# Two-layer trunk: gated delta net, then gated sliding-window attention

A Trainium2 kernel in raw Bass, and a series of changes to it. Each change is traced through the code, then its result is given.

The kernel runs a gated delta net layer and then a gated sliding-window attention layer, each closed by an output projection, a residual and a layer norm (`out_stage(0)`, `out_stage(1)`). Each large projection is split: ACT copies an operand to a float32r high part, DVE or Pool subtracts to get the low part, and PE sums three matmul passes in PSUM. The attention layer is a loop over 16 pairs of units, in which PE, ACT and DVE also compute one gate group per pass in PSUM bank 0. SP loads the eight output-weight slices through a small ring in SBUF, and the last pass of the loop already prepares the first slices of the second output stage. All order between engines comes from explicit semaphores such as `ohi`, `olo`, `wohi`, `wolo`, `z_group` and `z_t`, and tiles of different phases lie over the same SBUF bytes.

## The kernel

This version passes the check below. Parts that the changes do not touch are left out, as marked.

~~~python
from contextlib import ExitStack
import numpy as np
import concourse.bass as bass
from concourse import mybir
F32 = mybir.dt.float32
F32R = mybir.dt.float32r
ALU = mybir.AluOpType
ACT = mybir.ActivationFunctionType
P = 128
SEQ = 1024
DM = 1024
NT = SEQ // P
NK = DM // P
HALF = 512
ALPHA = float(4 ** 0.25)
EPS = 1e-6
LN_EPS = 1e-5
NEG = -1e30
GH = 8
CONV_K = 4
QKV_TILES = 3 * GH
TILES = QKV_TILES + GH
GDN_IN = 4112
GATE_COL = 128 * TILES
QKV_GROUPS = 2 * QKV_TILES
SH = 16
HD = 64
KVH = 2
SWA_Z0 = 1280
SCALE = HD ** -0.5
UNITS = SH // 4 * NT
WR = 9
SLICES = 2 * NK
TOKEN_BANKS = (0, 1, 6, 7)
LOGIT_BANKS = ((2, 3), (1, 4))
GATE_BANK, VALUE_BANK, PROB_BANK = 0, 5, 6
PAIRS = UNITS // 2
PASSES = 3
GROUP = NK * PASSES
STEP = 3
AT_ROOTS, AT_SCALE, AT_OUT = 0.1277, 0.1535, 0.215
AT_VALUES = 0.2498
AT_TOKEN = (0.2269, 0.2663)
AT_MATRIX, AT_MATRIX_STEP = 0.2837, 0.0233
AT_BLOCKS, AT_INVERSE, AT_INVERSE_STEP = 0.4843, 0.504, 0.0197
AT_SCAN, AT_SCAN_STEP = 0.5696, 0.0238
LAST_BLOCKS, LAST_INVERSE, LAST_SCAN, LAST_SCAN_STEP = 0.2209, 0.3486, 0.4255, 0.0229
GATE_FROM = 18
GATE_SPLIT = 10
OUT_BANKS = (0, 2, 4, 0, 2, 0, 2, 0)
EARLY, EARLY_OUT = (3, 1), (3, 3)
OUT_RING = (2, 3)
def slices_before(n, refill):
    if n < 2:
        return (2 * n, 2 * n + 1)
    if n < WR - 2:
        return (n + 2,)
    return range(WR, SLICES) if n == refill else ()
LAG_SCALAR = {"end": 1.7, "piece": 5.5, "A": 1.6, "B": 0.3, "M": 3.0, "T": 0.6, "L": 6.3}
LAG_VECTOR = {"piece": 0.9, "A": 0.1, "C": 0, "M": 0.8, "T": 1.9, "L": 7.5}
def plan(p, lag):
# ... lines 62 to 71 left out
    for i, g in enumerate(groups):
        t0 = GROUP * i
        for q in range(0, GROUP, STEP):
            events.append((t0 + q, 0, ("mm", g, q)))
        end = t0 + GROUP - 0.5
        events.append((end, 1, ("end", g, 0)))
        if g % 2 == 0 and g // 2 + 1 < TILES:
            events.append((t0 + 6.6, 1, ("weights", g // 2 + 1, 0)))
            if g // 2 + 2 < TILES:
                events.append((t0 + 15.9, 1, ("fetch", g // 2 + 2, 0)))
        if g % 2 == 0 and g // 2 + 1 < TILES:
            events.append((t0 + 6.8, 1, ("low", g // 2 + 1, 0)))
        for k in range(CONV_K if g < QKV_GROUPS else 2):
            if g < last:
# ... lines 86 to 116 left out
PLANS, SCALAR_PLANS, VECTOR_PLANS = ([plan(p, lag) for p in range(GH + 3)] for lag in ({}, LAG_SCALAR, LAG_VECTOR))
class Link:
    def __init__(self, eng, sem):
        self.eng, self.sem, self.n = eng, sem, 0
    def next(self, ins):
        ins.then_inc(self.sem, 1)
        self.n += 1
    def wait(self):
        self.eng.wait_ge(self.sem, self.n)
def hybrid_trunk(nc, x, a_w_in, a_conv, a_a_log, a_dt_bias, a_norm_g, a_w_out, b_w_in, b_sinks, b_w_out,
# ... lines 127 to 130 left out
    blocks_in = nc.dram_tensor("blocks_in", [2, NT * 4, 32, 32], F32).ap()
    gc_rows = nc.dram_tensor("gc_rows", [16, HALF], F32).ap()
    gc_heads = gc_rows.rearrange("(h a) (c j) -> h (a c) j", a=2, c=4)
    blocks_out = nc.dram_tensor("blocks_out", [2, NT * 4, 32, 32], F32).ap()
    ctx = ExitStack()
    with ctx:
        def sem(name):
            return ctx.enter_context(nc.semaphore(name))
        taken = [0]
        def sbuf(stack, name, shape, dt=F32):
            taken[0] += -(-4 * int(np.prod(shape[1:])) // 32) * 32
            return stack.enter_context(nc.sbuf_tensor(name, shape, dt))
        ps = ctx.enter_context(nc.psum_tensor("ps", [P, 8, HALF], F32))
# ... lines 144 to 150 left out
        def ring_buffers(slots, odd):
            for i in slots:
                qT[i] = sbuf(st, f"qT{i}", [P, SEQ])
                kT[i] = sbuf(st, f"kT{i}", [P, SEQ])
            nT[odd] = sbuf(st, f"nT{odd}", [P, NT, P])
        def chunk_buffers(odd):
            k_dec[odd] = sbuf(st, f"k_dec{odd}", [P, NT, P])
            v_tok[odd] = sbuf(st, f"v_tok{odd}", [P, NT, P])
            aT[odd] = sbuf(st, f"aT{odd}", [P, NT, P])
# ... lines 160 to 216 left out
        taken[0] = after_projection
        stz = ExitStack()
        z_hi, z_lo = [None] * 2, [None] * 2
        z_hi[1] = sbuf(stz, "z_hi1", [P, NK, P], F32R)
# ... lines 221 to 224 left out
        sm = {n: sbuf(stz, "sm_" + n, [P, 2, 4]) for n in ("max", "neg", "sum", "off", "sink", "den", "rden")}
        room1 = sbuf(stz, "room1", [P, (raw_at - 12 * DM - taken[0]) // 4])
        zg = sbuf(stz, "zg", [P, 3, SEQ])
        z_lo[0] = sbuf(stz, "z_lo0", [P, NK, P], F32R)
        room2 = sbuf(stz, "room2", [P, (spare_at - taken[0]) // 4])
        z_raw = sbuf(stz, "z_raw", [P, NK, P])
        z_hi[0] = sbuf(stz, "z_hi0", [P, NK, P], F32R)
        logit_far = sbuf(stz, "logit_far", [P, 2, 4, 2 * P])
        logit = [(logit_far, logit_near)[u // 2][:, u % 2] for u in range(4)]
        stz.close()
        st1.close()
        st.close()
        taken[0] = 0
        st = ExitStack()
        lng = sbuf(st, "lng", [P, DM])
        lnb = sbuf(st, "lnb", [P, DM])
        xres = sbuf(st, "xres", [P, 2, DM])
        yr = sbuf(st, "yr", [P, 2, DM])
        kv_hi = sbuf(st, "kv_hi", [P, NK, 2 * P], F32R)
        wo_hi, wo_lo = [None] * NK, [None] * NK
        for k in range(1, NK):
            wo_hi[k] = sbuf(st, f"wo_hi{k}", [P, DM], F32R)
        for k in range(1, NK):
            wo_lo[k] = sbuf(st, f"wo_lo{k}", [P, DM], F32R)
        stats = sbuf(st, "stats", [P, 2, 2, 6])
        mv = sbuf(st, "mv", [P, 2, 4])
        third = ExitStack()
        beside = sbuf(third, "beside", [P, 96])
        wo_third = sbuf(third, "wo_third", [P, DM])
        third.close()
        taken[0] -= 4 * (96 + DM)
        ws_raw = sbuf(st, "ws_raw", [P, 2, HALF])
        gap = sbuf(st, "gap", [P, (spare_at - taken[0]) // 4])
        wo_raw = sbuf(st, "wo_raw", [P, 2, DM])
        wo_hi[0] = sbuf(st, "wo_hi0", [P, DM], F32R)
        wo_lo[0] = sbuf(st, "wo_lo0", [P, DM], F32R)
        out_raw = [[wo_raw[:, 0, :], wo_raw[:, 1, :]] for _ in range(2)]
        out_raw[1].append(wo_third[:, :])
        st.close()
        s_const = sem("s_const")
        s_x = [sem(f"s_x{t}") for t in range(NT)]
        s_small = sem("s_small")
        s_xtr = sem("s_xtr")
        s_xhi = sem("s_xhi")
        s_xlo = sem("s_xlo")
        s_ctr = sem("s_ctr")
        s_cw = sem("s_cw")
# ... lines 272 to 330 left out
        s_ot = sem("s_ot")
        s_otev = sem("s_otev")
        L = []
        for i in range(2):
            L.append({n: sem(f"l{i}_{n}") for n in
                      ("ohi", "olo", "wohi", "wolo", "y", "params", "yev", "st", "sqrt", "dve", "ln",
                       "xtr", "xhi", "xlo")})
            L[i]["x"] = [sem(f"l{i}_x{j}") for j in range(2)]
            L[i]["o"] = [sem(f"l{i}_o{j}") for j in range(2)]
            L[i]["wr"] = [sem(f"l{i}_wr{j}") for j in range(OUT_RING[i])]
        q_c = sem("q_const")
        q_small = sem("q_small")
        q_kvraw = sem("q_kvraw")
        q_kvhi = sem("q_kvhi")
        q_kvlo = sem("q_kvlo")
        q_slice = sem("q_slice")
        q_raw = [sem(f"q_raw{i}") for i in range(2)]
        q_hi = sem("q_hi")
        q_lo = sem("q_lo")
# ... lines 350 to 353 left out
        q_tev = sem("q_tev")
        z_rawd = sem("z_rawd")
        z_his = sem("z_his")
        z_los = sem("z_los")
        z_group = sem("z_group")
        z_th = sem("z_th")
        z_t = sem("z_t")
        s_s = sem("s_s")
        s_logit = sem("s_logit")
        z_slice = sem("z_slice")
        s_neg = sem("s_neg")
        s_e = sem("s_e")
        s_norm = sem("s_norm")
        s_pt = sem("s_pt")
        s_pe0 = sem("s_pe0")
        s_pe1 = sem("s_pe1")
        s_pv = sem("s_pv")
        s_ob = sem("s_ob")
        s_bg = sem("s_bg")
# ... lines 373 to 376 left out
        def bank_free(eng, g):
            if g < 0:
                eng.wait_ge(s_gev, g + 3)
            elif g < QKV_GROUPS:
                eng.wait_ge(s_evac, g + 1)
            else:
                eng.wait_ge(s_zt, g - QKV_GROUPS + 1)
        def channel_tile(w):
            return (w % 3) * GH + w // 3 if w < QKV_TILES else w
        @block.sync
        def _(sp):
# ... lines 388 to 392 left out
            for i, buf in enumerate((qT[0], kT[0], qT[1])):
                sp.dma_start(buf[0:CONV_K, :], a_conv[0][:, DM * i:DM * (i + 1)]).then_inc(s_small, 16)
            sp.wait_ge(s_gr, 2)
            sp.dma_start(gc_rows.rearrange("r (c j) -> (r c) j", c=4), o_tok[0:64, 0, :]).then_inc(s_gio, 16)
            sp.wait_ge(s_gio, 16)
            def gc_broadcast(h):
                sp.dma_start(decay[:, :, :], gc_heads[h].partition_broadcast(P)).then_inc(s_gcb, 16)
# ... lines 400 to 419 left out
            def out_stage(i):
                s = L[i]
                for k in range(NK):
                    if i == 0 and k < 2:
                        sp.wait_ge(s_tr, 2 * GH)
                        sp.wait_ge(s_av, NT * (GH - 1))
                    if i == 1 and k == 0:
                        sp.wait_ge(z_los, NK)
                    if i == 1 and k == 1:
                        sp.wait_ge(z_group, 2 * (NK - 1))
                    if k >= OUT_RING[i]:
                        sp.wait_ge(s["wolo"], k - OUT_RING[i] + 1)
                    sp.dma_start(out_raw[i][k % OUT_RING[i]], w_out[i][k * P:(k + 1) * P, :])\
                      .then_inc(s["wr"][k % OUT_RING[i]], 16)
                sp.wait_ge(s["olo"], NK)
                sp.dma_start(lng[:, :], ln_g[i].partition_broadcast(P)).then_inc(s["params"], 16)
                sp.dma_start(lnb[:, :], ln_b[i].partition_broadcast(P)).then_inc(s["params"], 16)
                for t in range(NT):
                    if i == 0:
                        if t >= 2:
                            sp.wait_ge(s["yev"], 2 * (t - 1))
                        sp.dma_start(xres[:, t % 2, :], x[0, t * P:(t + 1) * P, :]).then_inc(s["x"][t % 2], 16)
                        if t == 3 or t == NT - 1:
                            b = t // 4
                            if b:
                                sp.wait_ge(q_kvlo, 1)
                            else:
                                sp.wait_ge(s_gated, 2 * GH)
                            sp.dma_start(kv_raw[:, :, :], wb_tiles[:, 4 * b:4 * b + 4, DM:DM + 2 * P])\
                              .then_inc(q_kvraw, 16)
                    else:
                        sp.wait_ge(s["ln"], t + 1)
                        sp.dma_start(out[0, t * P:(t + 1) * P, :], yr[:, t % 2, :]).then_inc(s["o"][t % 2], 16)
# ... lines 453 to 473 left out
        def _(pool):
# ... lines 475 to 487 left out
            def mask_decay(h):
                pool.wait_ge(s_gcb, 16 * (h + 1))
                pool.affine_select(out=decay[:, :, :], in_=decay[:, :, :], compare_op=ALU.is_ge, fill=NEG,
                                   base=0, pattern=[[0, NT], [1, P]], channel_multiplier=-1).then_inc(s_mask, 1)
# ... lines 492 to 519 left out
            def low_gate(j):
                pool.wait_ge(z_his, j + 1)
                if j == 0:
                    pool.wait_ge(q_lo, SLICES)
                if j >= 2:
                    pool.wait_ge(z_group, 2 * (j - 1))
                pool.tensor_tensor(z_lo[j % 2][:, :, :], z_raw[:, :, :], z_hi[j % 2][:, :, :].bitcast(F32),
                                   ALU.subtract).then_inc(z_los, 1)
            def apply_gate(j):
                pool.wait_ge(s_ob, NT // 2 * (j // 2 + 1))
                pool.wait_ge(z_t, 2 * (j + 1))
                pool.tensor_tensor(bT[:, j, :], zg[:, (j + 1) % 3, :], bT[:, j, :], ALU.mult).then_inc(s_bg, 1)
            low_gate(0)
# ... lines 533 to 541 left out
        def _(pe):
# ... lines 543 to 631 left out
            def level(h, i):
                n = nT[h % 2]
                if i == 0:
                    pe.wait_ge(s_xr, h + 1)
                    pe.wait_ge(s_m, NT * min(h + 2, GH))
                    if h >= 1:
                        pe.wait_ge(s_otev, 2 * h)
# ... lines 639 to 694 left out
            def transpose_out(h):
                pe.wait_ge(s_oscaled, h + 1)
                pe.wait_ge(s_m, NT * min(h + 2, GH))
                for b in range(2):
                    for c in range(4):
                        mm = pe.transpose(ps[:, 5 + b, c * P:(c + 1) * P], o_tok[:, 4 * b + c, :], ident[:, :])
                    mm.then_inc(s_ot, 1)
            def out_step(i, t, k):
                for half in range(2):
                    for j in range(PASSES):
                        lhs = (act_hi, act_hi, act_lo)[j]
                        rhs = (wo_hi, wo_lo, wo_hi)[j][k]
                        mm = pe.matmul(ps[:, OUT_BANKS[t] + half, :], lhs[:, k, t * P:(t + 1) * P],
                                       rhs[:, HALF * half:HALF * (half + 1)],
                                       start=(k == 0 and j == 0), stop=(k == NK - 1 and j == PASSES - 1))
                if k == NK - 1:
                    mm.then_inc(L[i]["y"], 1)
            def out_pair(i, k):
                pe.wait_ge(L[i]["olo"], k + 1)
                pe.wait_ge(L[i]["wolo"], k + 1)
                if i == 0 and k == 0:
                    pe.wait_ge(s_zt, 2 * GH)
                    pe.wait_ge(s_o, NT * GH)
                if i == 1 and k == 0:
                    pe.wait_ge(z_t, PAIRS)
                out_step(i, 0, k)
                out_step(i, 1, k)
            for p, events in enumerate(PLANS):
                for kind, a, b in events:
                    if kind == "mm" and a > 0:
                        project(a, b)
                    elif kind == "W" and a == 0:
                        out_pair(0, 0)
                    elif kind == "T":
# ... lines 729 to 762 left out
            def project_tokens(n):
                for k in range(NK):
                    mm = project_step(n, k)
                mm.then_inc(q_group, 1)
            def out_stage(i):
                s = L[i]
                def turn(t):
                    pe.wait_ge(s["ln"], t + 1)
                    for b in range(2):
                        n = 2 * t + b
                        if n >= 4:
                            pe.wait_ge(s["xlo"], n - 3)
                        elif n >= 2:
                            pe.wait_ge(s["yev"], 6)
                        for k in range(4):
                            mm = pe.transpose(ps[:, 4 + (n + 2) % 4, k * P:(k + 1) * P],
                                              tok[:, t, (4 * b + k) * P:(4 * b + k + 1) * P], ident[:, :])
                        mm.then_inc(s["xtr"], 1)
                before = (None, None, None, 0, 1, 3, 4, 5)
                for k in range(1 - i, NK):
                    out_pair(i, k)
                for t in range(2, NT):
                    if before[t] is not None:
                        pe.wait_ge(s["yev"], 2 * (before[t] + 1))
                    for k in range(NK):
                        out_step(i, t, k)
                    if i == 0:
                        for u in ((0,), (1,), (2, 3), (4,), (5,), (6,))[t - 2]:
                            turn(u)
                if i == 0:
                    project_tokens(0)
                    project_tokens(1)
                    turn(NT - 1)
# ... lines 796 to 830 left out
            def project_gate(g, third):
                j, b = g // 2, g % 2
                if third == 0:
                    pe.wait_ge(z_los, j + 1)
                    if g:
                        pe.wait_ge(z_t, g)
                for i in range(8 * third, 8 * third + 8):
                    k, q = i // PASSES, i % PASSES
                    lhs = (z_hi, z_hi, z_lo)[q][j % 2]
                    rhs = (act_hi, act_lo, act_hi)[q]
                    mm = pe.matmul(ps[:, GATE_BANK, :], lhs[:, k, :], rhs[:, k, HALF * b:HALF * (b + 1)],
                                   start=(i == 0), stop=(i == GROUP - 1))
                    if i == GROUP - 1:
                        mm.then_inc(z_group, 1)
                    elif g == PAIRS - 1 and q == PASSES - 1:
                        mm.then_inc(z_slice, 1)
            def turn_probs(u):
                pe.wait_ge(s_norm, u + 1)
                for w, done in ((0, s_pe0), (1, s_pe1)):
                    if u >= 1:
                        pe.wait_ge(done, u)
                    for i in range(4):
                        mm = pe.transpose(ps[:, PROB_BANK + w, i * P:(i + 1) * P], logit[u % 4][:, i, w * P:(w + 1) * P],
                                          ident[:, :])
                    mm.then_inc(s_pt, 1)
            def values(u):
                jj, n = u // NT, u % NT
# ... lines 858 to 869 left out
            for u in range(4):
                logits(u)
            for k in range(PAIRS):
                project_gate(k, 0)
                turn_probs(2 * k)
# ... lines 875 to 884 left out
        def _(act):
# ... lines 886 to 894 left out
            def high(w):
                act.wait_ge(s_wraw, 16 * (w + 2))
                if w >= 1:
                    act.wait_ge(s_group, 2 * w)
                act.activation(w_hi[w % 2][:, :, :], w_raw[:, :, :], ACT.Copy).then_inc(s_whi, 1)
            fetch(-1)
            act.wait_ge(s_const, 4)
            high(-1)
            for n in range(2 * NT):
                act.wait_ge(s_xtr, n + 1)
                t, b = n // 2, n % 2
                act.activation(act_hi[:, 4 * b:4 * b + 4, t * P:(t + 1) * P],
                               ps[:, 4 + n % 4, :].rearrange("p (k q) -> p k q", k=4), ACT.Copy).then_inc(s_xhi, 1)
                if n == 1:
                    fetch(0)
            high(0)
            fetch(1)
            for b in range(2):
                act.wait_ge(s_group, b + 1)
                act.activation(gates[:, HALF * b:HALF * (b + 1)], ps[0:16, b, :], ACT.Copy).then_inc(s_gev, 1)
            act.wait_ge(s_gd, 1)
            act.activation(gt[:, 4], gt[:, 0], ACT.Exp).then_inc(s_ga, 1)
# ... lines 917 to 925 left out
            def evacuate(g):
# ... lines 927 to 947 left out
                act.activation(conv[b], ps[:, b, :], ACT.Copy, scale=convw[:, CONV_K - 1, tile:tile + 1])
                act.activation(xs[:, b, CONV_K - 1:], ps[:, b, :], ACT.Copy).then_inc(s_evac, 1)
            def gate_tanh(g):
                act.wait_ge(s_tap, g + 1)
                if g:
                    act.wait_ge(s_silu, g)
                act.activation(th[:, :], conv[g % 2], ACT.Tanh).then_inc(s_th, 1)
            def token_major(h, i):
# ... lines 956 to 958 left out
                act.activation(v_tok[h % 2][:, 4 * i:4 * i + 4, :],
                               ps[:, 5, :].rearrange("p (c q) -> p c q", c=4), ACT.Copy).then_inc(s_tev, 1)
                for bank, slot, out_sum, done in ((7, 1, "ssk", s_sk), (6, 0, "ssq", s_sq)):
                    if bank == 7:
# ... lines 963 to 969 left out
            def squares(h, c):
                act.wait_ge(s_o, NT * h + c + 1)
                if NT * h + c >= 2:
                    act.wait_ge(s_sso, NT * h + c - 1)
                act.activation(sso_junk[:, c % 2, :], o_tok[:, c, :], ACT.Square, accum_out=sc["sso"][:, h, c:c + 1])\
                   .then_inc(s_sso, 1)
            def high_out(i, k):
                if i == 0:
                    act.wait_ge(s_group, 2 * TILES + 2)
                    act.wait_ge(s_gated, 2 * (k + 1))
                else:
                    act.wait_ge(z_slice, min(k + 1, NK - 1))
                    if k == NK - 1:
                        act.wait_ge(z_group, 2 * NK)
                    act.wait_ge(s_bg, k + 1)
                act.activation(act_hi[:, k, :], (tok, bT)[i][:, k, :], ACT.Copy).then_inc(L[i]["ohi"], 1)
            def high_wo(i, k):
                act.wait_ge(L[i]["wr"][k % OUT_RING[i]], 16 * (k // OUT_RING[i] + 1))
                if k == 1 and i == 0:
                    act.wait_ge(s_av, NT * GH)
                elif k == 1:
                    act.wait_ge(s_pv, UNITS)
                act.activation(wo_hi[k][:, :], out_raw[i][k % OUT_RING[i]], ACT.Copy).then_inc(L[i]["wohi"], 1)
            for p, events in enumerate(SCALAR_PLANS):
                h, o = p - 1, p - 3
                for kind, a, b in events:
                    r = b
                    if kind == "W":
                        high_out(0, a)
                        high_wo(0, a)
                    if kind == "end":
                        evacuate(a)
# ... lines 1002 to 1016 left out
                    elif kind == "OT":
                        for q in range(2):
                            act.wait_ge(s_ot, 2 * o + q + 1)
                            act.activation(tok[:, o, HALF * q:HALF * (q + 1)], ps[:, 5 + q, :], ACT.Copy)\
                               .then_inc(s_otev, 1)
                    elif kind == "M":
# ... lines 1023 to 1027 left out
                    elif kind == "L" and a == 0:
                        act.wait_ge(s_lv, 4 * r + 1)
                        src = ps[:, 6, 0:256].rearrange("p (c j) -> p c j", c=NT)
                        act.activation(uT[32:64, :, 0:32], src[32:64], ACT.Copy)
                        act.activation(uT[96:128, :, 0:32], src[96:128], ACT.Copy).then_inc(s_ut, 1)
                    elif kind == "L" and a == 2:
                        act.wait_ge(s_lv, 4 * r + 3)
                        act.activation(uT[64:128, :, :], ps[64:128, 6, :].rearrange("p (c j) -> p c j", c=NT),
                                       ACT.Copy).then_inc(s_ut, 1)
                    elif kind == "A" and a >= 1:
                        act.wait_ge(s_qs, 7 * r + a)
                        act.activation(q_state[:, :], ps[:, 3, 0:P], ACT.Copy, scale=sc["exp"][:, r, a:a + 1])\
                           .then_inc(s_oq, 1)
                        squares(r, a - 1)
                    elif kind == "B":
                        act.wait_ge(s_y, NT * r + a + 1)
                        act.activation(v_new[:, :], ps[:, 3, P:2 * P], ACT.Copy, scale=sc["cj"][:, r, a:a + 1])\
                           .then_inc(s_vnew, 1)
                    elif kind == "C" and a == NT - 1:
                        squares(r, a)
            def out_stage(i):
                s = L[i]
                for k in range(NK):
                    if k >= EARLY_OUT[i]:
                        high_out(i, k)
                    if k >= EARLY[i]:
                        high_wo(i, k)
                def high_x(t):
                    for b in range(2):
                        n = 2 * t + b
                        act.wait_ge(s["xtr"], n + 1)
                        act.activation(act_hi[:, 4 * b:4 * b + 4, t * P:(t + 1) * P],
                                       ps[:, 4 + (n + 2) % 4, :].rearrange("p (k q) -> p k q", k=4), ACT.Copy)\
                           .then_inc(s["xhi"], 1)
                for t in range(NT):
                    if i == 0 and t in (5, 7):
                        b = t // 2 - 2
                        act.wait_ge(q_kvraw, 16 * (b + 1))
                        act.activation(kv_hi[:, 4 * b:4 * b + 4, :], kv_raw[:, :, :], ACT.Copy).then_inc(q_kvhi, 1)
                    act.wait_ge(s["st"], t + 1)
                    act.activation(mv[:, t % 2, 3:4], mv[:, t % 2, 2:3], ACT.Sqrt).then_inc(s["sqrt"], 1)
                    if i == 0 and t >= 1:
                        high_x(t - 1)
                if i == 0:
                    high_x(NT - 1)
            out_stage(0)
            def high_gate(j):
                act.wait_ge(z_rawd, 16 * (j + 1))
                if j >= 2:
                    act.wait_ge(z_group, 2 * (j - 1))
                act.activation(z_hi[j % 2][:, :, :], z_raw[:, :, :], ACT.Copy).then_inc(z_his, 1)
            def high_slice(n):
                act.wait_ge(q_raw[n % 2], 16 * (n // 2 + 1))
                if n >= WR:
                    act.wait_ge(q_slice, n - WR + 1)
                act.activation(ws_hi[:, n % WR, :], ws_raw[:, n % 2, :], ACT.Copy).then_inc(q_hi, 1)
            for n in range(3 * NT):
                bl, t = n // NT, n % NT
# ... lines 1086 to 1090 left out
                if bl == 0:
                    act.activation(kd[:, :, (t + 1) * P:(t + 2) * P],
                                   ps[:, 2 + n % 2, 0:256].rearrange("p (a q) -> p a q", a=2), ACT.Copy)\
                       .then_inc(q_tev, 1)
                else:
                    act.activation(bT[:, 4 * (bl - 1):4 * bl, t * P:(t + 1) * P],
                                   ps[:, 2 + n % 2, :].rearrange("p (a q) -> p a q", a=4), ACT.Copy)\
                       .then_inc(q_tev, 1)
            def exponentials(u):
                act.wait_ge(s_neg, u + 1)
                if u >= 2:
                    act.wait_ge(s_norm, u - 1)
                for i in range(4):
                    act.activation(logit[u % 4][:, i, :], logit[u % 4][:, i, :], ACT.Exp,
                                   bias=sm["neg"][:, u % 2, i:i + 1], accum_out=sm["sum"][:, u % 2, i:i + 1])
                act.activation(sm["sink"][:, u % 2, :], sm["off"][:, u % 2, :], ACT.Exp).then_inc(s_e, 1)
            def probs(u):
                for w, done in ((0, s_pe0), (1, s_pe1)):
                    act.wait_ge(s_pt, 2 * u + w + 1)
                    if u >= 2:
                        act.wait_ge(s_pv, u - 1)
                    act.activation(prob[:, u % 2, w], ps[:, PROB_BANK + w, :].rearrange("p (i q) -> p i q", i=4), ACT.Copy)\
                       .then_inc(done, 1)
            exponentials(0)
            exponentials(1)
            for k in range(PAIRS):
                if k % 2 == 0 and k // 2 + 1 < NK:
                    high_gate(k // 2 + 1)
                if k + 1 < PAIRS:
                    exponentials(2 * k + 2)
                else:
                    act.wait_ge(s_pt, 2 * (UNITS - 2))
                    high_wo(1, 0)
                probs(2 * k)
                if k + 1 < PAIRS:
                    exponentials(2 * k + 3)
                else:
                    high_out(1, 0)
                    high_out(1, 1)
                probs(2 * k + 1)
                act.wait_ge(z_group, k + 1)
                if k:
                    act.wait_ge(z_t, k)
                act.activation(zt[:, :], ps[:, GATE_BANK, :], ACT.Tanh, scale=0.5).then_inc(z_th, 1)
            high_out(1, 2)
            out_stage(1)
        @block.vector
        def _(dve):
            own = Link(dve, s_dve)
            def low(w):
                dve.wait_ge(s_whi, w + 2)
                dve.tensor_tensor(w_lo[w % 2][:, :, :], w_raw[:, :, :], w_hi[w % 2][:, :, :].bitcast(F32),
                                  ALU.subtract).then_inc(s_wlo, 1)
            low(-1)
            for n in range(2 * NT):
# ... lines 1146 to 1148 left out
                dve.tensor_tensor(act_lo[cut], ps[:, 4 + n % 4, :].rearrange("p (k q) -> p k q", k=4),
                                  act_hi[cut].bitcast(F32), ALU.subtract).then_inc(s_xlo, 1)
            low(0)
            dve.wait_ge(s_ctr, 1)
# ... lines 1153 to 1157 left out
            own.next(dve.tensor_tensor(gt[:, 1], lg[:, GH:2 * GH, :],
                                       bias2[:, 0, :].unsqueeze(2).broadcast_to([P, GH, NT]), ALU.add))
            dve.tensor_scalar(gt[:, 0], lg[:, 0:GH, :], -1.0, 80.0, ALU.mult, ALU.min).then_inc(s_gd, 1)
            own.wait()
            own.next(dve.tensor_scalar(gt[:, 2], gt[:, 1], -1.0, None, ALU.mult))
            own.wait()
            dve.tensor_tensor(gt[:, 3], gt[:, 1], gt[:, 2], ALU.min).then_inc(s_gd, 1)
            dve.wait_ge(s_ga, 3)
            own.next(dve.scalar_tensor_tensor(gt[:, 2], gt[:, 1], 0.0, gt[:, 6], ALU.max, ALU.add))
# ... lines 1167 to 1177 left out
            dve.wait_ge(s_gd, 5)
            dve.tensor_tensor(gt[:, 1], gt[:, 0], sc["gc"][:, :, :], ALU.subtract).then_inc(s_gd, 1)
            dve.wait_ge(s_ga, 6)
            dve.tensor_scalar(sc["ngc"][:, :, :], sc["gc"][:, :, :], -1.0, None, ALU.mult).then_inc(s_gr, 1)
# ... lines 1182 to 1242 left out
            def matrices(h, c):
# ... lines 1244 to 1250 left out
                dve.tensor_tensor(aT[h % 2][:, c, :], ps[:, bank, P:2 * P], decay[:, c, :], ALU.mult)\
                   .then_inc(s_m, 1)
            def low_out(i, k):
                dve.wait_ge(L[i]["ohi"], k + 1)
                dve.tensor_tensor(act_lo[:, k, :], (tok, bT)[i][:, k, :], act_hi[:, k, :].bitcast(F32), ALU.subtract)\
                   .then_inc(L[i]["olo"], 1)
            def low_wo(i, k):
                dve.wait_ge(L[i]["wohi"], k + 1)
                if k >= NK - 2:
                    dve.wait_ge((s_gated, s_bg)[i], (2 * GH, NK)[i])
                dve.tensor_tensor(wo_lo[k][:, :], out_raw[i][k % OUT_RING[i]], wo_hi[k][:, :].bitcast(F32), ALU.subtract)\
                   .then_inc(L[i]["wolo"], 1)
            for p, events in enumerate(VECTOR_PLANS):
                h, o = p - 1, p - 3
                for kind, a, b in events:
                    r = b
                    if kind == "W":
                        low_out(0, a)
                        low_wo(0, a)
                    if kind == "piece":
                        piece(a, b)
# ... lines 1272 to 1343 left out
                            dve.tensor_copy(o_tok[:, 0, :], ps[:, 2, P:2 * P]).then_inc(s_o, 1)
                        else:
                            dve.wait_ge(s_oq, 7 * r + a)
                            dve.tensor_tensor(o_tok[:, a, :], ps[:, 2, P:2 * P], q_state[:, :], ALU.add)\
                               .then_inc(s_o, 1)
            def out_stage(i):
                s = L[i]
                own = Link(dve, s["dve"])
                for k in range(NK):
                    if k >= EARLY_OUT[i]:
                        low_out(i, k)
                    if k >= EARLY[i]:
                        low_wo(i, k)
                def low_x(t):
                    for b in range(2):
                        n = 2 * t + b
                        dve.wait_ge(s["xhi"], n + 1)
                        cut = (slice(None), slice(4 * b, 4 * b + 4), slice(t * P, (t + 1) * P))
                        dve.tensor_tensor(act_lo[cut], ps[:, 4 + (n + 2) % 4, :].rearrange("p (k q) -> p k q", k=4),
                                          act_hi[cut].bitcast(F32), ALU.subtract).then_inc(s["xlo"], 1)
                dve.wait_ge(s["params"], 32)
                for t in range(NT):
                    if i == 0 and t in (5, 7):
                        b = t // 2 - 2
                        dve.wait_ge(q_kvhi, b + 1)
                        dve.wait_ge(s["wolo"], NK)
                        dve.tensor_tensor(kv_lo[:, 4 * b:4 * b + 4, :], kv_raw[:, :, :],
                                          kv_hi[:, 4 * b:4 * b + 4, :].bitcast(F32), ALU.subtract).then_inc(q_kvlo, 1)
                    q = t % 2
                    dve.wait_ge(s["y"], t + 1)
                    if i == 0:
                        dve.wait_ge(s["x"][q], 16 * (t // 2 + 1))
                    elif t >= 2:
                        dve.wait_ge(s["o"][q], 16 * (t // 2))
                    if t:
                        dve.wait_ge(s["ln"], t)
                    x_old = xres[:, q, :] if i == 0 else tok[:, t, :]
                    for half in range(2):
                        cut = slice(HALF * half, HALF * (half + 1))
                        dve.scalar_tensor_tensor(yr[:, q, cut], x_old[:, cut], ALPHA, ps[:, OUT_BANKS[t] + half, :],
                                                 ALU.mult, ALU.add).then_inc(s["yev"], 1)
                    for half in range(2):
                        dve.wait_ge(s["yev"], 2 * t + half + 1)
                        own.next(dve.bn_stats(stats[:, q, half, :], yr[:, q, HALF * half:HALF * (half + 1)]))
                    own.wait()
                    own.next(dve.bn_aggr(mv[:, q, 0:2], stats[:, q, :, :].rearrange("p a b -> p (a b)")))
                    own.wait()
                    dve.tensor_scalar(mv[:, q, 2:3], mv[:, q, 1:2], LN_EPS, None, ALU.add).then_inc(s["st"], 1)
                    dve.wait_ge(s["sqrt"], t + 1)
                    own.next(dve.reciprocal(mv[:, q, 3:4], mv[:, q, 3:4]))
                    own.wait()
                    own.next(dve.tensor_scalar(yr[:, q, :], yr[:, q, :], mv[:, q, 0:1], mv[:, q, 3:4],
                                               ALU.subtract, ALU.mult))
                    own.wait()
                    own.next(dve.tensor_tensor(yr[:, q, :], yr[:, q, :], lng[:, :], ALU.mult))
                    own.wait()
                    dst = tok[:, t, :] if i == 0 else yr[:, q, :]
                    dve.tensor_tensor(dst, yr[:, q, :], lnb[:, :], ALU.add).then_inc(s["ln"], 1)
                    if i == 0 and t >= 1:
                        low_x(t - 1)
                if i == 0:
                    low_x(NT - 1)
            out_stage(0)
            own = Link(dve, q_dve)
            def low_slice(n):
                dve.wait_ge(q_hi, n + 1)
                dve.tensor_tensor(ws_lo[:, n % WR, :], ws_raw[:, n % 2, :], ws_hi[:, n % WR, :].bitcast(F32),
                                  ALU.subtract).then_inc(q_lo, 1)
            dve.wait_ge(q_small, 48)
            for n in range(3 * NT):
# ... lines 1414 to 1444 left out
            def biased(u):
                jj, n, q = u // NT, u % NT, u % 2
                dve.wait_ge(s_s, u + 1)
                if u >= 4:
                    dve.wait_ge(s_pt, 2 * (u - 3))
                if u >= 2:
                    dve.wait_ge(s_neg, u - 1)
                for i in range(4):
                    head = 4 * jj + i
                    ins = dve.tensor_tensor_reduce(logit[u % 4][:, i, :],
                                                   ps[:, LOGIT_BANKS[q][i % 2], 256 * (i // 2):256 * (i // 2 + 1)],
                                                   window[:, min(n, 1), :], SCALE, sinks[:, head:head + 1],
                                                   ALU.add, ALU.max, sm["max"][:, q, i:i + 1])
                    if i == 3:
                        ins.then_inc(s_logit, 1)
                    else:
                        own.next(ins)
                own.wait()
                dve.wait_ge(s_logit, u + 1)
                if u >= 2:
                    dve.wait_ge(s_e, u - 1)
                own.next(dve.tensor_scalar(sm["neg"][:, q, :], sm["max"][:, q, :], -1.0, None, ALU.mult))
                dve.tensor_tensor(sm["off"][:, q, :], sinks[:, 4 * jj:4 * jj + 4], sm["max"][:, q, :],
                                  ALU.subtract).then_inc(s_neg, 1)
            def normalized(u):
                q = u % 2
                dve.wait_ge(s_e, u + 1)
                if u >= 2:
                    dve.wait_ge(s_norm, u - 1)
                own.next(dve.tensor_tensor(sm["den"][:, q, :], sm["sum"][:, q, :], sm["sink"][:, q, :], ALU.add))
                own.wait()
                own.next(dve.reciprocal(sm["rden"][:, q, :], sm["den"][:, q, :]))
                own.wait()
                for i in range(4):
                    ins = dve.tensor_scalar(logit[u % 4][:, i, :], logit[u % 4][:, i, :], sm["rden"][:, q, i:i + 1], None,
                                            ALU.mult)
                    if i == 3:
                        ins.then_inc(s_norm, 1)
                    else:
                        own.next(ins)
            def branch(k):
                jj, n = 2 * k // NT, 2 * k % NT
                dve.wait_ge(s_pv, 2 * k + 2)
                dve.tensor_scalar(bT[:, 2 * jj:2 * jj + 2, n * P:(n + 2) * P].rearrange("p a (u q) -> p a u q", u=2),
                                  ps[:, VALUE_BANK, :].rearrange("p (u a q) -> p a u q", u=2, a=2), 0.5, None,
                                  ALU.mult).then_inc(s_ob, 1)
            def gate(g):
                j, b = g // 2, g % 2
                dve.wait_ge(z_th, g + 1)
                if j >= 3:
                    dve.wait_ge(s_bg, j - 2)
                dve.scalar_tensor_tensor(zg[:, (j + 1) % 3, HALF * b:HALF * (b + 1)], zt[:, :], 1.0, ps[:, GATE_BANK, :],
                                         ALU.add, ALU.mult).then_inc(z_t, 1)
            biased(0)
            biased(1)
            normalized(0)
            normalized(1)
            for k in range(PAIRS):
                if k + 1 < PAIRS:
                    biased(2 * k + 2)
                    biased(2 * k + 3)
                    normalized(2 * k + 2)
                else:
                    dve.wait_ge(s_pt, 2 * (UNITS - 2))
                    low_wo(1, 0)
                    low_out(1, 0)
                    low_out(1, 1)
                gate(k)
                if k + 1 < PAIRS:
                    normalized(2 * k + 3)
                branch(k)
            low_out(1, 2)
            out_stage(1)
_INS = ["x", "a_w_in", "a_conv", "a_a_log", "a_dt_bias", "a_norm_g", "a_w_out", "b_w_in", "b_sinks", "b_w_out",
        "ln_g", "ln_b"]
def rope_tables():
    half = HD // 2
    inv = np.float32(10000.0) ** (-np.arange(half, dtype=np.float32) / np.float32(half))
    ang = np.arange(SEQ, dtype=np.float32)[:, None] * inv[None, :]
    cos, sin = np.cos(ang), np.sin(ang)
    return (np.concatenate([cos, cos], axis=1).astype(np.float32),
            np.concatenate([-sin, sin], axis=1).astype(np.float32))
def kernel(**inputs):
# ... lines 1528 to 1533 left out
    for name, a in named:
        arrays[f"in_{name}"] = a
        args.append(nc.dram_tensor(f"in_{name}", a.shape, mybir.dt.from_np(a.dtype), kind="ExternalInput").ap())
    args.append(nc.dram_tensor("out_0", (1, SEQ, DM), F32, kind="ExternalOutput").ap())
# ... lines 1538 to 1541 left out
~~~

## The check

Each version is built for the chip and then run in the instruction-level simulator with its race detector on. The run must end, and the outputs must be finite and agree with the reference within bounds. A version can fail by a data race (a PSUM bank conflict among them), a semaphore race, a deadlock, NaN or inf, wrong values, a read of memory that it has not written, or a refusal by the build. The simulator fills memory that was never written with NaN and refuses most reads of bytes that still belong to an earlier tile.

## Change 1, to the kernel above

~~~diff
--- before.py
+++ after.py
@@ -49,7 +49,6 @@
 GATE_SPLIT = 10
 OUT_BANKS = (0, 2, 4, 0, 2, 0, 2, 0)
 EARLY, EARLY_OUT = (3, 1), (3, 3)
-OUT_RING = (2, 3)
 def slices_before(n, refill):
     if n < 2:
         return (2 * n, 2 * n + 1)
@@ -258,8 +257,6 @@
         wo_raw = sbuf(st, "wo_raw", [P, 2, DM])
         wo_hi[0] = sbuf(st, "wo_hi0", [P, DM], F32R)
         wo_lo[0] = sbuf(st, "wo_lo0", [P, DM], F32R)
-        out_raw = [[wo_raw[:, 0, :], wo_raw[:, 1, :]] for _ in range(2)]
-        out_raw[1].append(wo_third[:, :])
         st.close()
         s_const = sem("s_const")
         s_x = [sem(f"s_x{t}") for t in range(NT)]
@@ -337,7 +334,7 @@
                        "xtr", "xhi", "xlo")})
             L[i]["x"] = [sem(f"l{i}_x{j}") for j in range(2)]
             L[i]["o"] = [sem(f"l{i}_o{j}") for j in range(2)]
-            L[i]["wr"] = [sem(f"l{i}_wr{j}") for j in range(OUT_RING[i])]
+            L[i]["wr"] = [sem(f"l{i}_wr{j}") for j in range(2)]
         q_c = sem("q_const")
         q_small = sem("q_small")
         q_kvraw = sem("q_kvraw")
@@ -427,10 +424,9 @@
                         sp.wait_ge(z_los, NK)
                     if i == 1 and k == 1:
                         sp.wait_ge(z_group, 2 * (NK - 1))
-                    if k >= OUT_RING[i]:
-                        sp.wait_ge(s["wolo"], k - OUT_RING[i] + 1)
-                    sp.dma_start(out_raw[i][k % OUT_RING[i]], w_out[i][k * P:(k + 1) * P, :])\
-                      .then_inc(s["wr"][k % OUT_RING[i]], 16)
+                    if k >= 2:
+                        sp.wait_ge(s["wolo"], k - 1)
+                    sp.dma_start(wo_raw[:, k % 2, :], w_out[i][k * P:(k + 1) * P, :]).then_inc(s["wr"][k % 2], 16)
                 sp.wait_ge(s["olo"], NK)
                 sp.dma_start(lng[:, :], ln_g[i].partition_broadcast(P)).then_inc(s["params"], 16)
                 sp.dma_start(lnb[:, :], ln_b[i].partition_broadcast(P)).then_inc(s["params"], 16)
@@ -984,12 +980,12 @@
                     act.wait_ge(s_bg, k + 1)
                 act.activation(act_hi[:, k, :], (tok, bT)[i][:, k, :], ACT.Copy).then_inc(L[i]["ohi"], 1)
             def high_wo(i, k):
-                act.wait_ge(L[i]["wr"][k % OUT_RING[i]], 16 * (k // OUT_RING[i] + 1))
+                act.wait_ge(L[i]["wr"][k % 2], 16 * (k // 2 + 1))
                 if k == 1 and i == 0:
                     act.wait_ge(s_av, NT * GH)
                 elif k == 1:
                     act.wait_ge(s_pv, UNITS)
-                act.activation(wo_hi[k][:, :], out_raw[i][k % OUT_RING[i]], ACT.Copy).then_inc(L[i]["wohi"], 1)
+                act.activation(wo_hi[k][:, :], wo_raw[:, k % 2, :], ACT.Copy).then_inc(L[i]["wohi"], 1)
             for p, events in enumerate(SCALAR_PLANS):
                 h, o = p - 1, p - 3
                 for kind, a, b in events:
@@ -1258,7 +1254,7 @@
                 dve.wait_ge(L[i]["wohi"], k + 1)
                 if k >= NK - 2:
                     dve.wait_ge((s_gated, s_bg)[i], (2 * GH, NK)[i])
-                dve.tensor_tensor(wo_lo[k][:, :], out_raw[i][k % OUT_RING[i]], wo_hi[k][:, :].bitcast(F32), ALU.subtract)\
+                dve.tensor_tensor(wo_lo[k][:, :], wo_raw[:, k % 2, :], wo_hi[k][:, :].bitcast(F32), ALU.subtract)\
                    .then_inc(L[i]["wolo"], 1)
             for p, events in enumerate(VECTOR_PLANS):
                 h, o = p - 1, p - 3
~~~

The change cuts the second output stage's weight ring from three slots to two, so that both stages load, split and subtract through `wo_raw[:, k % 2, :]`, and it drops `OUT_RING` and `out_raw`. Two things are to be checked: whether the `wolo` wait of `k - 1` covers the last read of each reused slot, and whether every `wr` wait in `high_wo` matches the load of slice `k`.

SP sends slice k, for k from 0 to 7, to `wo_raw[:, k % 2, :]`. From k = 2 on, slice k - 2 lay there before. `high_wo(i, k - 2)` reads it, and then `low_wo(i, k - 2)`, which waits for `wohi` of k - 1. `wolo` rises by one per `low_wo`, in slice order, and VectorE's queue is a strict FIFO (the Trainium skill, "PSUM — Partial Sum Buffer"). So `sp.wait_ge(s["wolo"], k - 1)` passes only after both reads of slice k - 2.

`wr[k % 2]` rises by 16 per load of one slot, and slice k is load k // 2 + 1 of its slot: slices 0, 2, 4 and 6 bring 16, 32, 48 and 64. Two loads of one slot are never in flight together, since the later one waits for `wolo`. `high_wo` waits for `16 * (k // 2 + 1)`, the full count of slice k, and `low_wo` follows through `wohi`.

Slice 2 of the second stage now waits for `wolo` of 1. `low_wo(1, 0)` gives it in the last pass, and the waits ahead of it, such as those for slice 0 and for `s_pt` of 60, need no later slice, so no circle closes.

Verdict: it passes the check.

Result: the version passed the check.

## Change 2, to the kernel above

~~~diff
--- before.py
+++ after.py
@@ -1132,7 +1132,9 @@
                 if k:
                     act.wait_ge(z_t, k)
                 act.activation(zt[:, :], ps[:, GATE_BANK, :], ACT.Tanh, scale=0.5).then_inc(z_th, 1)
-            high_out(1, 2)
+            high_out(1, 0)
+            act.wait_ge(s_pt, 2 * (UNITS - 2))
+            high_wo(1, 0)
             out_stage(1)
         @block.vector
         def _(dve):
@@ -1258,7 +1260,7 @@
                 dve.wait_ge(L[i]["wohi"], k + 1)
                 if k >= NK - 2:
                     dve.wait_ge((s_gated, s_bg)[i], (2 * GH, NK)[i])
-                dve.tensor_tensor(wo_lo[k][:, :], out_raw[i][k % OUT_RING[i]], wo_hi[k][:, :].bitcast(F32), ALU.subtract)\
+                dve.tensor_tensor(wo_lo[k][:, :], wo_raw[:, k % 2, :], wo_hi[k][:, :].bitcast(F32), ALU.subtract)\
                    .then_inc(L[i]["wolo"], 1)
             for p, events in enumerate(VECTOR_PLANS):
                 h, o = p - 1, p - 3
~~~

The change replaces the scalar engine's closing `high_out(1, 2)` with `high_out(1, 0)`, an `s_pt` wait and `high_wo(1, 0)`, and makes `low_wo` read `wo_raw[:, k % 2, :]`. Two things are to be checked: whether each slice of `act_hi` and `wo_hi` is written exactly once for the second stage, and whether the slot that `low_wo` reads holds the slice from which `wo_hi[k]` was made.

In the last pass, k = 15, ACT runs `high_wo(1, 0)`, `high_out(1, 0)` and `high_out(1, 1)`. Behind the loop it now runs `high_out(1, 0)` and `high_wo(1, 0)` again, and `out_stage(1)` starts `high_out` at slice 3. Slice 2 is never written for this stage. DVE reads `act_hi[:, 0, :]` in `low_out(1, 0)` of its pass 15, on `ohi` of 1 from the first call.

Before the second write ACT waits for `s_pt` 64, `s_pv` 30, `z_group` 16, `z_t` 15, `z_slice` 2 and `s_bg` 2. `z_t` of 15 comes from `gate(14)` and `s_pt` of 64 leads back to `normalized(31)`, both in DVE's pass 14. ACT never waits for `olo`, so the second write of slice 0 is unordered against that read: a data race.

`OUT_RING[1]` is 3, so slice 2 of the weights lies in `wo_third`, and `low_wo(1, 2)` reads the wrong slot. It needs `wohi` of 3, which ACT gives after the repeated `high_out(1, 0)`, so the race on `act_hi` is met first.

Verdict: it fails with a data race.

Result: the version failed with a data race.

~~~text
RaceCondition: Single-core race (core 0)
WRITE(act_hi) without proper synchronization with prior op READ(act_hi) which is DVE instruction #1539, but this WRITE is only synchronized with DVE instructions through #1536.
Prior Instruction I-13129 : DVE TensorTensor wait:S[l1_ohi]>=1 out=[dt.float32r@act_lo_set:[[8192, 128], [1, 1024]]] in=[dt.float32@bT_set:[[8192, 128], [1, 1024]], dt.float32@act_hi_set:[[8192, 128], [1, 1024]]] op=AluOpType.subtract  update:S[l1_olo]++1
Current Instruction I-10126 : ACT Activation wait:S[s_bg]>=1 out=[dt.float32r@act_hi_set:[[8192, 128], [1, 1024]]] in=[dt.float32@bT_set:[[8192, 128], [1, 1024]], 0, 1, 0] func=ActivationFunctionType.Copy  update:S[l1_ohi]++1
~~~

## Change 3, to the kernel above

~~~diff
--- before.py
+++ after.py
@@ -1258,7 +1258,7 @@
                 dve.wait_ge(L[i]["wohi"], k + 1)
                 if k >= NK - 2:
                     dve.wait_ge((s_gated, s_bg)[i], (2 * GH, NK)[i])
-                dve.tensor_tensor(wo_lo[k][:, :], out_raw[i][k % OUT_RING[i]], wo_hi[k][:, :].bitcast(F32), ALU.subtract)\
+                dve.tensor_tensor(wo_lo[k][:, :], wo_raw[:, k % 2, :], wo_hi[k][:, :].bitcast(F32), ALU.subtract)\
                    .then_inc(L[i]["wolo"], 1)
             for p, events in enumerate(VECTOR_PLANS):
                 h, o = p - 1, p - 3
~~~

The change makes `low_wo` read its raw weights from `wo_raw[:, k % 2, :]` instead of `out_raw[i][k % OUT_RING[i]]`. Two things are to be checked: whether in both stages that slot holds the slice `k` from which `high_wo` made `wo_hi[k]`, and whether the `wolo` wait before each load orders that load after every read of the slot it overwrites.

`OUT_RING` is `(2, 3)`. In stage 0, `out_raw[0]` holds the two halves of `wo_raw` and the index is already `k % 2`, so the same bytes are read. In stage 1, SP puts slices 0 and 1 into the halves of `wo_raw`, slice 2 into `wo_third` and slice 3 into `wo_raw[:, 0, :]`. `high_wo(1, 2)` copies from `wo_third`, but `low_wo(1, 2)` now takes `wo_raw[:, 0, :]`, where slice 0 or slice 3 lies. Slices 0 and 1 still match, so k = 2 is the first mismatch.

SP sends slice 3 once `wolo` is 3 - 3 + 1 = 1, that is, after `low_wo(1, 0)`. It does not wait for `low_wo(1, 2)`, which brings the third count. On the other side `low_wo(1, 2)` waits for `wohi` of 3, and the only `wr` waits of this stage behind that are for 16 on each of `wr[0]`, `wr[1]` and `wr[2]`. The load of slice 3 takes `wr[0]` to 32, for which `high_wo(1, 3)` is the first to wait.

DVE thus reads slot 0 of `wo_raw` while the load of slice 3 may be landing there, and neither waits for the other: a data race with wrong data either way.

Verdict: it fails with a data race.

Result: the version failed with a data race.

~~~text
RaceCondition: Single-core race (core 0)
READ(wo_raw) without proper synchronization with prior op WRITE(wo_raw) that updates l1_wr0 to 32, but this READ only waited on l1_wr0 >= 16. The prior op is SDMA packets on HWDGE queue of SP (qSPDynamicHW) engines 0,1,2,3,4,5,6,7,8,9,10,11,12,13,14,15 (#153 on engine 0).
Prior Instruction I-293 :  SP DMACopy wait:S[l1_wolo]>=1 out=[dt.float32@wo_raw_set:[[2048, 128], [1, 1024]]] in=[dt.float32@in_b_w_out_set+393216:[[1024, 128], [1, 1024]]] queue=qSPDynamicHW mode=Copy oob_is_err=True cce_op=AluOpType.bypass single_packet=False ant_dge_precooked=True  update:S[l1_wr0]+=16
[cut]
~~~

## Change 4, to the kernel above

~~~diff
--- before.py
+++ after.py
@@ -1350,9 +1350,8 @@
                 s = L[i]
                 own = Link(dve, s["dve"])
                 for k in range(NK):
-                    if k >= EARLY_OUT[i]:
+                    if k >= EARLY[i]:
                         low_out(i, k)
-                    if k >= EARLY[i]:
                         low_wo(i, k)
                 def low_x(t):
                     for b in range(2):
@@ -1504,16 +1503,13 @@
                     biased(2 * k + 2)
                     biased(2 * k + 3)
                     normalized(2 * k + 2)
-                else:
-                    dve.wait_ge(s_pt, 2 * (UNITS - 2))
-                    low_wo(1, 0)
-                    low_out(1, 0)
-                    low_out(1, 1)
                 gate(k)
                 if k + 1 < PAIRS:
                     normalized(2 * k + 3)
                 branch(k)
-            low_out(1, 2)
+            low_out(1, 0)
+            dve.wait_ge(s_pt, 2 * (UNITS - 2))
+            low_wo(1, 0)
             out_stage(1)
 _INS = ["x", "a_w_in", "a_conv", "a_a_log", "a_dt_bias", "a_norm_g", "a_w_out", "b_w_in", "b_sinks", "b_w_out",
         "ln_g", "ln_b"]
~~~

The change moves the vector engine's `low_out` and `low_wo` calls for slice 0 behind the last `gate` and `branch`, and leaves slices 1 and 2 of `low_out` to `out_stage(1)`. Two things are to be checked: whether `olo` and `wolo` still count each slice once and in order, and whether no engine needs one of the moved results before the last `gate` or `branch` can run.

`EARLY[0]` and `EARLY_OUT[0]` are both 3, so stage 0 keeps its calls. In stage 1, DVE runs `low_out(1, 0)` and `low_wo(1, 0)` behind the loop, and `out_stage(1)` runs both for k = 1 to 7, since `EARLY[1]` is 1. `olo` and `wolo` each get eight counts in slice order. ACT is untouched, so `ohi` of k + 1 still means slice k is written. The `s_pt` wait for 60 still precedes the write of `wo_lo[0]`, whose bytes held `logit[1]`, last read by `turn_probs(29)`.

`gate(15)` waits for `z_th` of 16, from ACT's tanh, which needs `z_group` 16 and `z_t` 15. `project_gate(15, 0)` needs `z_los` 8 and `z_t` 15. `branch(15)` needs `s_pv` of 32. None of these waits names `olo` or `wolo`.

The moved counts are first awaited by `out_pair(1, 0)` and by SP's load of slice 3, both output-stage work; SP sends slices 0 to 2 without `wolo`. `out_pair(1, 0)` also keeps its wait for `z_t` of 16, so bank 0 is still written after the last gate read.

Verdict: it passes the check.

Result: the version passed the check.

## Change 5, on top of change 1

~~~diff
--- before.py
+++ after.py
@@ -48,7 +48,7 @@
 GATE_FROM = 18
 GATE_SPLIT = 10
 OUT_BANKS = (0, 2, 4, 0, 2, 0, 2, 0)
-EARLY, EARLY_OUT = (3, 1), (3, 3)
+EARLY = (3, 1)
 def slices_before(n, refill):
     if n < 2:
         return (2 * n, 2 * n + 1)
@@ -247,11 +247,6 @@
             wo_lo[k] = sbuf(st, f"wo_lo{k}", [P, DM], F32R)
         stats = sbuf(st, "stats", [P, 2, 2, 6])
         mv = sbuf(st, "mv", [P, 2, 4])
-        third = ExitStack()
-        beside = sbuf(third, "beside", [P, 96])
-        wo_third = sbuf(third, "wo_third", [P, DM])
-        third.close()
-        taken[0] -= 4 * (96 + DM)
         ws_raw = sbuf(st, "ws_raw", [P, 2, HALF])
         gap = sbuf(st, "gap", [P, (spare_at - taken[0]) // 4])
         wo_raw = sbuf(st, "wo_raw", [P, 2, DM])
@@ -357,7 +352,6 @@
         z_t = sem("z_t")
         s_s = sem("s_s")
         s_logit = sem("s_logit")
-        z_slice = sem("z_slice")
         s_neg = sem("s_neg")
         s_e = sem("s_e")
         s_norm = sem("s_norm")
@@ -711,8 +705,6 @@
                 if i == 0 and k == 0:
                     pe.wait_ge(s_zt, 2 * GH)
                     pe.wait_ge(s_o, NT * GH)
-                if i == 1 and k == 0:
-                    pe.wait_ge(z_t, PAIRS)
                 out_step(i, 0, k)
                 out_step(i, 1, k)
             for p, events in enumerate(PLANS):
@@ -836,10 +828,8 @@
                     rhs = (act_hi, act_lo, act_hi)[q]
                     mm = pe.matmul(ps[:, GATE_BANK, :], lhs[:, k, :], rhs[:, k, HALF * b:HALF * (b + 1)],
                                    start=(i == 0), stop=(i == GROUP - 1))
-                    if i == GROUP - 1:
-                        mm.then_inc(z_group, 1)
-                    elif g == PAIRS - 1 and q == PASSES - 1:
-                        mm.then_inc(z_slice, 1)
+                if third == 2:
+                    mm.then_inc(z_group, 1)
             def turn_probs(u):
                 pe.wait_ge(s_norm, u + 1)
                 for w, done in ((0, s_pe0), (1, s_pe1)):
@@ -974,9 +964,7 @@
                     act.wait_ge(s_group, 2 * TILES + 2)
                     act.wait_ge(s_gated, 2 * (k + 1))
                 else:
-                    act.wait_ge(z_slice, min(k + 1, NK - 1))
-                    if k == NK - 1:
-                        act.wait_ge(z_group, 2 * NK)
+                    act.wait_ge(z_group, 2 * NK)
                     act.wait_ge(s_bg, k + 1)
                 act.activation(act_hi[:, k, :], (tok, bT)[i][:, k, :], ACT.Copy).then_inc(L[i]["ohi"], 1)
             def high_wo(i, k):
@@ -1044,9 +1032,8 @@
             def out_stage(i):
                 s = L[i]
                 for k in range(NK):
-                    if k >= EARLY_OUT[i]:
+                    if k >= EARLY[i]:
                         high_out(i, k)
-                    if k >= EARLY[i]:
                         high_wo(i, k)
                 def high_x(t):
                     for b in range(2):
@@ -1114,21 +1101,17 @@
                     high_gate(k // 2 + 1)
                 if k + 1 < PAIRS:
                     exponentials(2 * k + 2)
-                else:
-                    act.wait_ge(s_pt, 2 * (UNITS - 2))
-                    high_wo(1, 0)
                 probs(2 * k)
                 if k + 1 < PAIRS:
                     exponentials(2 * k + 3)
-                else:
-                    high_out(1, 0)
-                    high_out(1, 1)
                 probs(2 * k + 1)
                 act.wait_ge(z_group, k + 1)
                 if k:
                     act.wait_ge(z_t, k)
                 act.activation(zt[:, :], ps[:, GATE_BANK, :], ACT.Tanh, scale=0.5).then_inc(z_th, 1)
-            high_out(1, 2)
+            high_out(1, 0)
+            act.wait_ge(s_pt, 2 * (UNITS - 2))
+            high_wo(1, 0)
             out_stage(1)
         @block.vector
         def _(dve):
@@ -1346,9 +1329,8 @@
                 s = L[i]
                 own = Link(dve, s["dve"])
                 for k in range(NK):
-                    if k >= EARLY_OUT[i]:
+                    if k >= EARLY[i]:
                         low_out(i, k)
-                    if k >= EARLY[i]:
                         low_wo(i, k)
                 def low_x(t):
                     for b in range(2):
@@ -1500,16 +1482,13 @@
                     biased(2 * k + 2)
                     biased(2 * k + 3)
                     normalized(2 * k + 2)
-                else:
-                    dve.wait_ge(s_pt, 2 * (UNITS - 2))
-                    low_wo(1, 0)
-                    low_out(1, 0)
-                    low_out(1, 1)
                 gate(k)
                 if k + 1 < PAIRS:
                     normalized(2 * k + 3)
                 branch(k)
-            low_out(1, 2)
+            low_out(1, 0)
+            dve.wait_ge(s_pt, 2 * (UNITS - 2))
+            low_wo(1, 0)
             out_stage(1)
 _INS = ["x", "a_w_in", "a_conv", "a_a_log", "a_dt_bias", "a_norm_g", "a_w_out", "b_w_in", "b_sinks", "b_w_out",
         "ln_g", "ln_b"]
~~~

The change moves the second stage's early splits behind the pair loop, replaces `z_slice` with `z_group`, and drops `wo_third`'s reservation and the tensor engine's `z_t` wait in `out_pair`. Two things are to be checked: whether `olo` reaches 1 only after `gate(PAIRS - 1)` has read `GATE_BANK`, and whether `act_hi` and `act_lo` are overwritten only after the last gate matmul has read them.

DVE ends its loop with `gate(15)` and `branch(15)`, and `low_out(1, 0)` stands behind them. The Trainium skill ("PSUM — Partial Sum Buffer") states that VectorE's queue is a strict FIFO and that matmuls complete in program order. The first count of `olo` therefore follows the read of bank 0 by `gate(15)`, which itself waits for `z_th` of 16, so ACT's tanh has read the bank too. `out_pair(1, 0)` waits for `olo` of 1 before it writes bank 0, and that wait now does what the `z_t` wait did.

`z_group` rises once per group, on the last of its 24 matmuls, when `third == 2`. Sixteen groups make 16, which is `2 * NK`. Every `high_out(1, k)` waits for 16, so all gate reads of `act_hi` and `act_lo` are over. `low_out(1, k)` waits for `ohi` of k + 1 and writes `act_lo` later still.

Slice 0 runs once behind the loop and slices 1 to 7 once in `out_stage(1)`, on both engines. The dropped reservation added 4 * (96 + DM) bytes to `taken[0]` and took them off again, and the version it starts from no longer uses `wo_third`.

Verdict: it passes the check.

Result: the version passed the check.

## Change 6, to the kernel above

~~~diff
--- before.py
+++ after.py
@@ -989,7 +989,7 @@
                     act.wait_ge(s_av, NT * GH)
                 elif k == 1:
                     act.wait_ge(s_pv, UNITS)
-                act.activation(wo_hi[k][:, :], out_raw[i][k % OUT_RING[i]], ACT.Copy).then_inc(L[i]["wohi"], 1)
+                act.activation(wo_hi[k][:, :], wo_raw[:, k % 2, :], ACT.Copy).then_inc(L[i]["wohi"], 1)
             for p, events in enumerate(SCALAR_PLANS):
                 h, o = p - 1, p - 3
                 for kind, a, b in events:
@@ -1048,9 +1048,8 @@
             def out_stage(i):
                 s = L[i]
                 for k in range(NK):
-                    if k >= EARLY_OUT[i]:
+                    if k >= EARLY[i]:
                         high_out(i, k)
-                    if k >= EARLY[i]:
                         high_wo(i, k)
                 def high_x(t):
                     for b in range(2):
~~~

The change makes `high_wo` read `wo_raw[:, k % 2, :]` and makes the scalar engine's `out_stage` start `high_out` at `EARLY[i]` rather than `EARLY_OUT[i]`. Two things are to be checked: whether in the second stage that slot holds slice `k` when `high_wo` reads it, and whether `high_out(1, k)` runs once per slice so that `ohi` of `k + 1` means slice `k` is written.

In stage 1 `OUT_RING[1]` is 3: slice 2 goes to `wo_third`, and `wo_raw[:, 0, :]` holds slice 0 until SP sends slice 3 there on `wolo` of 1. `high_wo(1, 2)` waits for `wr[2]` of 16 and now reads `wo_raw[:, 0, :]`, which never holds slice 2. That is a fault, but ACT reaches it only after `high_out(1, 1)`, `high_wo(1, 1)` and `high_out(1, 2)` of `out_stage(1)`.

`high_out(1, 0)` and `high_out(1, 1)` run in pass 15 and `high_out(1, 2)` behind the loop. `EARLY[1]` is 1, so `out_stage(1)` runs `high_out` for k = 1 to 7, repeating slices 1 and 2; `ohi` would end at 10. DVE reads `act_hi[:, 1, :]` in `low_out(1, 1)` of its pass 15, on `ohi` of 2.

Between its two writes of slice 1, ACT waits for `s_pt` 64, `s_pv` 30, `z_group` 16, `z_t` 15, `z_slice` 3 and `s_bg` 3. `z_t` of 15 is `gate(14)` and `s_pt` of 64 leads back to `normalized(31)`, both in DVE's pass 14. None of these waits leads back to `olo`, so the repeated write races with the read by `low_out(1, 1)`.

Verdict: it fails with a data race.

Result: the version failed with a data race.

~~~text
RaceCondition: Single-core race (core 0)
WRITE(act_hi) without proper synchronization with prior op READ(act_hi) which is DVE instruction #1540, but this WRITE is only synchronized with DVE instructions through #1536.
Prior Instruction I-13134 : DVE TensorTensor wait:S[l1_ohi]>=2 out=[dt.float32r@act_lo_set+1024:[[8192, 128], [1, 1024]]] in=[dt.float32@bT_set+1024:[[8192, 128], [1, 1024]], dt.float32@act_hi_set+1024:[[8192, 128], [1, 1024]]] op=AluOpType.subtract  update:S[l1_olo]++1
Current Instruction I-10129 : ACT Activation wait:S[s_bg]>=2 out=[dt.float32r@act_hi_set+1024:[[8192, 128], [1, 1024]]] in=[dt.float32@bT_set+1024:[[8192, 128], [1, 1024]], 0, 1, 0] func=ActivationFunctionType.Copy  update:S[l1_ohi]++1
~~~

## Change 7, on top of change 1

~~~diff
--- before.py
+++ after.py
@@ -48,7 +48,7 @@
 GATE_FROM = 18
 GATE_SPLIT = 10
 OUT_BANKS = (0, 2, 4, 0, 2, 0, 2, 0)
-EARLY, EARLY_OUT = (3, 1), (3, 3)
+EARLY = (3, 1)
 def slices_before(n, refill):
     if n < 2:
         return (2 * n, 2 * n + 1)
@@ -247,11 +247,6 @@
             wo_lo[k] = sbuf(st, f"wo_lo{k}", [P, DM], F32R)
         stats = sbuf(st, "stats", [P, 2, 2, 6])
         mv = sbuf(st, "mv", [P, 2, 4])
-        third = ExitStack()
-        beside = sbuf(third, "beside", [P, 96])
-        wo_third = sbuf(third, "wo_third", [P, DM])
-        third.close()
-        taken[0] -= 4 * (96 + DM)
         ws_raw = sbuf(st, "ws_raw", [P, 2, HALF])
         gap = sbuf(st, "gap", [P, (spare_at - taken[0]) // 4])
         wo_raw = sbuf(st, "wo_raw", [P, 2, DM])
@@ -711,8 +706,6 @@
                 if i == 0 and k == 0:
                     pe.wait_ge(s_zt, 2 * GH)
                     pe.wait_ge(s_o, NT * GH)
-                if i == 1 and k == 0:
-                    pe.wait_ge(z_t, PAIRS)
                 out_step(i, 0, k)
                 out_step(i, 1, k)
             for p, events in enumerate(PLANS):
@@ -1044,9 +1037,8 @@
             def out_stage(i):
                 s = L[i]
                 for k in range(NK):
-                    if k >= EARLY_OUT[i]:
+                    if k >= EARLY[i]:
                         high_out(i, k)
-                    if k >= EARLY[i]:
                         high_wo(i, k)
                 def high_x(t):
                     for b in range(2):
@@ -1122,13 +1114,11 @@
                     exponentials(2 * k + 3)
                 else:
                     high_out(1, 0)
-                    high_out(1, 1)
                 probs(2 * k + 1)
                 act.wait_ge(z_group, k + 1)
                 if k:
                     act.wait_ge(z_t, k)
                 act.activation(zt[:, :], ps[:, GATE_BANK, :], ACT.Tanh, scale=0.5).then_inc(z_th, 1)
-            high_out(1, 2)
             out_stage(1)
         @block.vector
         def _(dve):
@@ -1346,9 +1336,8 @@
                 s = L[i]
                 own = Link(dve, s["dve"])
                 for k in range(NK):
-                    if k >= EARLY_OUT[i]:
+                    if k >= EARLY[i]:
                         low_out(i, k)
-                    if k >= EARLY[i]:
                         low_wo(i, k)
                 def low_x(t):
                     for b in range(2):
@@ -1504,12 +1493,10 @@
                     dve.wait_ge(s_pt, 2 * (UNITS - 2))
                     low_wo(1, 0)
                     low_out(1, 0)
-                    low_out(1, 1)
                 gate(k)
                 if k + 1 < PAIRS:
                     normalized(2 * k + 3)
                 branch(k)
-            low_out(1, 2)
             out_stage(1)
 _INS = ["x", "a_w_in", "a_conv", "a_a_log", "a_dt_bias", "a_norm_g", "a_w_out", "b_w_in", "b_sinks", "b_w_out",
         "ln_g", "ln_b"]
~~~

The change leaves slices 1 and 2 of the second stage's `high_out` and `low_out` to `out_stage(1)`, and drops `wo_third`'s reservation and the `z_t` wait in `out_pair`. Two things are to be checked: whether `out_pair(1, 0)` writes bank 0 only after `gate(PAIRS - 1)` has read `GATE_BANK`, and whether each slice of `high_out` and `low_out` still runs exactly once.

`out_pair(1, 0)` now waits only for `olo` of 1 and `wolo` of 1. DVE gives both in pass 15 through `low_wo(1, 0)` and `low_out(1, 0)`, which stand before `gate(15)`. Their inputs come from ACT's `high_wo(1, 0)` and `high_out(1, 0)`, which stand before the tanh of that pass. Both counts can be complete while neither reader of `GATE_BANK` has run.

`GATE_BANK` is 0 and `OUT_BANKS[0]` is 0, so `out_step(1, 0, 0)` writes bank 0 on all 128 partitions. The tanh waits for `z_group` 16 and `z_t` 15, which place it behind the last gate matmul, not ahead of `out_step`. On PE, `project_gate` waits for `z_t` up to 15; the dropped line alone waited for 16. PE's writes and ACT's read of bank 0 are unordered. A chip is harmed as well: the Trainium skill ("PSUM — Partial Sum Buffer") says such a collision raises an error and corrupts reads, and `start` overwrites the gate sum.

The counts hold: slice 0 of `high_out` and `low_out` runs in the last pass and slices 1 to 7 in `out_stage(1)`, eight each.

Verdict: it fails with a data race.

Result: the version failed with a data race.

~~~text
PsumBankConflict: PSUM bank conflict (core 0): Activation READ(ps) and the earlier PE WRITE(ps) both use PSUM bank 0, partitions 0-31, and nothing orders them: the earlier instruction is PE instruction #4814 and engine Activation is only synchronized with PE instructions through #4803. Two engines may not access one 2048-byte PSUM bank within the same 32-partition quadrant at the same time, reads included and whether or not their bytes overlap (here partitions 0-127 on PE and 0-127 on Activation): the bank is one single-ported RAM per partition and the hardware does not arbitrate. On trn2 the NEFF runs to completion and NRT reports TRAINIUM_NC_ERROR_TYPE_PSUM_COLLISION (NRT_EXEC_COMPLETED_WITH_ERR, code 1004), a colliding read can return corrupted data and a colliding Activation or DVE write is mostly dropped; measured for every pairing of a PE write, an Activation read or write and a DVE read or write in one block, clean across quadrants and across banks. Order the two with a semaphore wait, or put them on different banks. (neuron-cc's scheduler fences such pairs, in a pass concourse does not run; Tile serializes the accesses to each PSUM bank.)
[cut]
~~~

## Change 8, to the kernel above

~~~diff
--- before.py
+++ after.py
@@ -1118,15 +1118,9 @@
                     high_gate(k // 2 + 1)
                 if k + 1 < PAIRS:
                     exponentials(2 * k + 2)
-                else:
-                    act.wait_ge(s_pt, 2 * (UNITS - 2))
-                    high_wo(1, 0)
                 probs(2 * k)
                 if k + 1 < PAIRS:
                     exponentials(2 * k + 3)
-                else:
-                    high_out(1, 0)
-                    high_out(1, 1)
                 probs(2 * k + 1)
                 act.wait_ge(z_group, k + 1)
                 if k:
~~~

The change removes `high_wo(1, 0)`, `high_out(1, 0)`, `high_out(1, 1)` and the `s_pt` wait from the last pass of the scalar engine's pair loop. Two things are to be checked: whether `wo_hi[0]` and the first two slices of `act_hi` are written for the second stage before they are read, and whether `ohi` and `wohi` reach every count for which `low_out` and `low_wo` wait.

`high_wo(1, 0)` stood only in the removed branch, and `out_stage(1)` starts `high_wo` at `EARLY[1]`, 1. Nothing writes `wo_hi[0]` for the second stage. Its bytes begin 8192 bytes past `spare_at`, behind `wo_raw`; `logit_far` begins at the same place, behind `z_raw` and `z_hi[0]`. The attention loop has filled them as `logit[0]`, last with unit 28, so they belong to `logit_far`.

DVE still runs `low_wo(1, 0)` in pass 15, waiting for `wohi` of 1. ACT finishes its loop on `z_group` 16 and `z_t` 15, both due without that call, runs `high_out(1, 2)` and then `high_wo(1, 1)`, whose increment makes `wohi` 1. That call waits for `s_pv` of 32, which cannot depend on `branch(15)`, since `branch(15)` waits for it too. `low_wo(1, 0)` takes it for slice 0 and reads `wo_hi[0]`: a read of bytes that still belong to an earlier tile.

Slices 0 and 1 of `act_hi` are not written for the stage either. `ohi` gets six counts, from slices 2 to 7, and `wohi` seven, so `low_out(1, 6)` would wait for 7 for ever. That lies in `out_stage(1)`, behind `low_wo(1, 0)` in DVE's order, so the read is met first.

Verdict: it reads memory that it has not written, or goes out of bounds.

Result: the version read memory that it had not written, or went out of bounds.

~~~text
RuntimeError: Attempt to read data for sbuf tensor wo_hi0 (id: 120) accessed memory that's potentially conflicting with
  - logit_far (line 142, 
~~~
